# A change to a kernel

A Trainium2 kernel in raw Bass. Each change is traced through the code before it is run; then its result is given, and at the end why.

## The inputs

From the reference program:

~~~python
D_MODEL = 2048
BATCH = 1
SEQ = 256
DEPTH = 1
CHUNK = 64
H_A = 8
DK_A = 128
DV_A = 128
D_A = H_A * DK_A
H_B = 8
DH_B = 128
D_B = H_B * DH_B
N_PAST_CHUNKS = 8
BAND = N_PAST_CHUNKS + 1
REL_FUTURE = CHUNK - 1
REL_PAST = 2 * CHUNK - 1
N_REL = REL_FUTURE + REL_PAST + 1
D_FF = -(-8 * D_MODEL // (3 * 256)) * 256
N_IN = 4 * D_A + 3 * D_B + 2 * D_MODEL
EPS = 1e-6
HEAD_DIM = 128
MIX_WIDTH = D_MODEL
NSA_HEADS = MIX_WIDTH // 2 // HEAD_DIM
NSA_KV_GROUPS = 2
NSA_HPG = NSA_HEADS // NSA_KV_GROUPS
MOBA_HEADS = MIX_WIDTH // 2 // HEAD_DIM
CMP_LEN = 32
CMP_STRIDE = 16
CMP_HIDDEN = HEAD_DIM
SEL_LEN = 64
SEL_TOPK = 16
WINDOW = 512
MOBA_BLOCK = 256
MOBA_TOPK = 3
D_FF_2 = 4 * D_MODEL
ROPE_THETA = 10000.0
NSA_Q_CHUNK = 64
MOBA_Q_CHUNK = 16
NSA_Q_W = NSA_HEADS * HEAD_DIM
NSA_KV_W = NSA_KV_GROUPS * HEAD_DIM
NSA_GATE_W = 3 * NSA_HEADS
MOBA_W = MOBA_HEADS * HEAD_DIM
IN_WIDTHS = (NSA_Q_W,) + (NSA_KV_W,) * 6 + (NSA_GATE_W, MOBA_W, MOBA_W, MOBA_W)
def setup_inputs(seed=0):
    out = dict(first_inputs(seed))
    for name, value in second_inputs(seed + 1).items():
        if name != "x":
            out[name + "_2"] = value
    return out
def setup_inputs(seed=0):
    import zlib
    import numpy as np
    out = dict(_drawn_inputs(seed))
    spreads = {}
    factors = {'b_gate': 8.0,
     'norm_mix': 5.456,
     'norm_ffn': 15.317,
     'hgrn_lb_logits': 2.867,
     'hgrn_out_gain': 7.875,
     'q_gain': 8.0,
     'k_gain': 8.0,
     'rel_bias': 22.733,
     'b_ada_2': 12.529,
     'pre_norm_mix_2': 47.143,
     'post_norm_mix_2': 200.0,
     'cmp_k_pos_2': 64.0,
     'cmp_v_pos_2': 165.602,
     'pre_norm_ffn_2': 200.0,
     'post_norm_ffn_2': 200.0,
     'cmp_k_w1_2': 4.017,
     'cmp_k_w2_2': 4.114,
     'cmp_v_w1_2': 3.511,
     'cmp_v_w2_2': 2.873}
    for name, (base, spread) in spreads.items():
        noise = np.random.default_rng([zlib.crc32(name.encode()), seed]).standard_normal(out[name].shape)
        drawn = base * np.exp(spread * noise) if base else spread * noise
        out[name] = __import__('jax').numpy.asarray(drawn.astype(out[name].dtype))
    for name, factor in factors.items():
        out[name] = (out[name] * factor).astype(out[name].dtype)
    return out
~~~

## The kernel

This version passes the check below. Parts that the changes do not touch are left out, as marked.

~~~python
from contextlib import ExitStack
import numpy as np
import concourse.bass as bass
from concourse import mybir
F32 = mybir.dt.float32
F32R = mybir.dt.float32r
U8 = mybir.dt.uint8
ACT = mybir.ActivationFunctionType
ALU = mybir.AluOpType
AX = mybir.AxisListType
ds = bass.ds
P = 128
T = 256
TT = T // P
D = 2048
KT = D // P
H = 8
# ... lines 18 to 27 left out
SCALE = float(P) ** -0.5
# ... lines 29 to 31 left out
KU = 2
GCOL = 512
# ... lines 34 to 36 left out
GT = GCOL // P
# ... lines 38 to 54 left out
N_PAIRED = 7
EXT = 384
# ... lines 57 to 126 left out
def build(nc, A, out, scratch):
    with ExitStack() as ctx:
# ... lines 129 to 131 left out
        def S(name):
            if name not in sems:
                sems[name] = ctx.enter_context(nc.semaphore(name))
            return sems[name]
# ... lines 136 to 144 left out
        arena = sb("arena", [P, 11 * BLK + BLK // 2])
# ... lines 146 to 161 left out
        acc = ctx.enter_context(nc.psum_tensor("acc", [P, 2, 2 * GCOL], F32))
        W = ctx.enter_context(nc.psum_tensor("W", [P, 4, 512], F32))
        Wf = W[:].rearrange("p a b -> p (a b)")
        def blk(i, n=1):
            return arena[:, i * BLK:int((i + n) * BLK)]
# ... lines 167 to 170 left out
        def V(name, n=1, at=0):
            return col[:, COLS[name] + at:COLS[name] + at + n]
# ... lines 173 to 188 left out
        mT = tiles(blk(0, 2))
# ... lines 190 to 194 left out
        TH = H * P
# ... lines 196 to 213 left out
        def tokens(ap):
            return ap.rearrange("p (t n) -> p t n", t=TT)
# ... lines 216 to 219 left out
        def bank(x, i, j):
            return x[32 * i:32 * i + 32, j * 256:(j + 1) * 256]
        def cols(ap, c):
            return ap[:, :, c * GCOL:(c + 1) * GCOL]
        X = tokens(blk(2, 2))
        gtmp = blk(4, 0.5)
        gt2 = tokens(gtmp)
        act32 = blk(5)
        junk = blk(6).rearrange("p (c t n) -> p c t n", c=2, t=TT)
        O = tokens(blk(0, 2))
        OB = tokens(blk(8, 2))
        rowB = blk(7)
        h32 = tiles(blk(4, 2))
        turned = Wf[:, 0:2 * GCOL]
        UP = [acc[:, (PHASES["ffn2"][1] + h) % 2] for h in range(2)]
        DOWN = [Wf[:, 0:2 * GCOL], Wf[:, 2 * GCOL:], UP[0], UP[1]]
# ... lines 236 to 241 stand in the diff
        vwin = arena[:, 2560:3072].rearrange("p (t n) -> p t n", t=TT)
        cx = blk(9)
        cxp = [y[:].rearrange("p a b -> p (a b)")[:, 0:60 * CMP_LEN].rearrange("p (l e c) -> p l e c", e=2, c=30)
               for y in (yH, yL)]
        hidP = W[0:60, 3, 0:256].rearrange("p (k n) -> p k n", k=2)
        hidS = W[:, 3, 256:316].rearrange("p (k c) -> p k c", k=2)
# ... lines 248 to 255 left out
        roped = [tokens(b[:, 0:1024]) for b in turns]
        swung = [tokens(b[:, 1024:2048]) for b in turns]
# ... lines 258 to 310 left out
        def _(sp):
            pl = Place()
            def load(src, shape=None, split=True):
# ... lines 314 to 316 left out
                dst = raw[:, s].rearrange("p (k n) -> p k n", k=shape or KU)
                sp.dma_start(dst, src).then_inc(landed[s], 16)
                pl.u += 1
                if split and pl.follows():
                    m, k0 = (pl.a + pl.oa) * GT + pl.j // 2, pl.j % 2 * UW
# ... lines 322 to 325 left out
            def group(w, c0, units, k0=0):
                for u in range(units):
                    load(wv[w][:, k0 + u * KU:k0 + (u + 1) * KU, c0:c0 + GCOL])
# ... lines 329 to 334 left out
            sp.dma_start(col[:], A["cols"]).then_inc(S("cols_in"), 16)
            for u in range(8):
                src = A["xT"].rearrange("(k p) t -> p k t", p=P)[:, KU * u:KU * (u + 1)]
                sp.dma_start(x0[:, KU * u:KU * (u + 1)], src).then_inc(S(f"x_in{u}"), 16)
# ... lines 339 to 439 left out
            for t in range(TT):
                for c in range(4):
                    sp.wait_ge(S("x_done"), 4 * t + c + 1)
                    sp.dma_start(out[t * P:(t + 1) * P, c * GCOL:(c + 1) * GCOL], cols(X, c)[:, t]).then_inc(S("stored"), 16)
            sp.wait_ge(S("stored"), 128)
        @block.gpsimd
        def _(pool):
            def gate_bias(n):
                src = bass.AP(A["b_gate"].tensor, n * GCOL, [[0, P], [1, GCOL]])
                pool.dma_start(brow[n], src).then_inc(S(f"bias_in{n % 2}"), 16)
# ... lines 450 to 464 left out
            src = bass.AP(scratch.tensor, 0, [[1, P], [EXT, H], [1, T]])
            pool.dma_start(tiles(HK), src).then_inc(S("hk_in"), 16)
# ... lines 467 to 472 left out
            pool.dma_start(X, A["x"].rearrange("(t p) n -> p t n", p=P)).then_inc(S("x_again"), 16)
# ... lines 474 to 495 left out
        def _(act):
            pl = Place()
            def hi():
# ... lines 499 to 502 left out
                act.activation(whi[:, v], raw[:, s], ACT.Copy).then_inc(S("w_hi"), 1)
# ... lines 504 to 507 left out
            def group(units=8, hooks={}, begin=0):
                for u in range(begin, units):
                    hi()
                    if u in hooks:
                        hooks[u]()
                pl.g += 1
# ... lines 514 to 526 left out
            def root(k):
                act.wait_ge(S("nm_tot"), k)
                act.activation(rs[:, k], tot, ACT.Sqrt, bias=epsc, scale=1.0 / D).then_inc(S("nm_root"), 1)
            def norm_hi(k, c, h32):
                act.wait_ge(S("h_ready"), 4 * (k - 1) + c + 1)
                act.activation(hH[:, 4 * c:4 * c + 4], h32[:, 4 * c:4 * c + 4], ACT.Copy).then_inc(S("h_hi"), 1)
            def modulated(index, shift):
                for u in range(8):
                    if u in (4, 6):
                        hi()
                    for j in (2 * u, 2 * u + 1):
                        act.wait_ge(S("h_mod"), 16 * (index - 2) + j + 1)
# ... lines 539 to 550 left out
                def run():
                    act.wait_ge(S(f"x_rows{t}"), 16)
                    act.activation(blk(6 + t), xn0[:, t], ACT.Square, accum_out=tot[:, t:t + 1]).then_inc(S("x_sq"), 1)
                return run
            def first_root():
                act.wait_ge(S("tables_in"), 16)
                act.wait_ge(S("x_sq"), TT)
                act.activation(rs[:, 0], tot, ACT.Sqrt, bias=epsc, scale=1.0 / D).then_inc(S("nm_root"), 1)
# ... lines 559 to 561 left out
            def evac_sig(g, v, dst, sem):
                def run():
                    if g == 0:
                        act.wait_ge(S("rs0_in"), 1)
                    a = tokens(full(g, v))
                    for t in range(TT):
                        ins = act.activation(dst[:, t], a[:, t], ACT.Sigmoid, scale=rs[:, 0, t:t + 1])
                    ins.then_inc(S(sem), 1)
                return run
            def evac_copy(g, v, dst, sem, scaled=True):
                def run():
                    a = tokens(full(g, v))
                    if scaled:
                        for t in range(TT):
                            ins = act.activation(dst[:, t], a[:, t], ACT.Identity, scale=rs[:, 0, t:t + 1])
                    else:
                        ins = act.activation(dst, a, ACT.Copy)
                    ins.then_inc(S(sem), 1)
                return run
            def q_copy(i):
                def run():
                    act.wait_ge(S("fq_turn"), 2 + i + 1)
                    src = acc[:, i].rearrange("p (h t s) -> p t h s", h=GT, t=TT)
                    for t in range(TT):
                        ins = act.activation(by_tile(qa, t, slice(GT * i, GT * (i + 1))), src[:, t], ACT.Copy)
                    ins.then_inc(S("q_in"), 1)
# ... lines 588 to 592 left out
            def level_exp(l):
                def run():
                    act.wait_ge(S("c_diff"), l)
                    k, q = dec[:, 0:TH], dec[:, TH:2 * TH]
                    src = q if l < N_PAIRED else Cb[:, TH:2 * TH]
                    act.activation(k, k, ACT.Exp, scale=-1.0)
                    act.activation(q, src, ACT.Exp).then_inc(S("c_exp"), 1)
                return run
            def values_copy():
                act.wait_ge(S("i_mm"), 1)
                act.activation(iav[:, 1], Wf[:, 1024:2048], ACT.Copy).then_inc(S("i_in"), 1)
# ... lines 604 to 623 left out
            hv = lambda b, i: halfv(tokens(b), i)
# ... lines 625 to 640 left out
            def off_copy():
                act.wait_ge(S("lvl"), N_PAIRED + 1)
                act.activation(reversed_last(off.rearrange("p (h s) -> p h s", h=H)), Wf[:, 0:TH].rearrange("p (h s) -> p h s", h=H), ACT.Copy)\
                   .then_inc(S("off_in"), 1)
            def head_square(k):
                def run():
                    src = (ob, qb, kb)[k]
                    if k == 0:
                        act.wait_ge(S("o_mm"), 1)
                        act.wait_ge(S("ext_out"), 16)
                        act.activation(ob, Wf, ACT.Copy).then_inc(S("o_in"), 1)
                        act.wait_ge(S("o_in"), 1)
                    else:
                        act.wait_ge(S("hn_sum"), k)
                        act.wait_ge(S("qk_in"), 4)
                    act.activation(Cb, src, ACT.Square).then_inc(S("hn_sq"), 1)
                return run
            def head_root(k):
                def run():
                    act.wait_ge(S("hn_sum"), k + 1)
                    act.activation(rr[:, 0], rr[:, 2], ACT.Sqrt, bias=epsc, scale=1.0 / P).then_inc(S("hn_root"), 1)
                return run
            def ya_hi():
                act.wait_ge(S("hn_turn"), 1)
                for h in range(H):
                    ins = act.activation(yH[:, h], Wf[:, h * T:(h + 1) * T], ACT.Identity, scale=V("out_gain", 1, h))
                ins.then_inc(S("y_hi"), 1)
            def head_copy(k):
                def run():
                    x, g = ((qb, q_scale), (kb, V("k_gain")))[k - 1]
                    act.wait_ge(S("hn_turn"), k + 1)
                    act.activation(backward(x) if k == 1 else x.rearrange("p (j t) -> p j t", t=P),
                                   Wf.rearrange("p (j t) -> p j t", t=P), ACT.Identity, scale=g).then_inc(S("hn_done"), 1)
                return run
            def gate_sig(n, dst):
                def run():
                    act.wait_ge(S("gate_lin"), n + 1)
                    x = cols(dst, n % 4)
                    act.activation(x, x, ACT.Sigmoid).then_inc(S("gate_in"), 1)
# ... lines 680 to 686 left out
            def att(n, n0, n1):
                if n0 <= n - 3 < n1 and jobs[n - 3][7]:
                    kind, q, k, vs, y, head, fst, lst, gt = jobs[n - 3]
                    act.wait_ge(S("att_pv"), n - 3 + 1)
                    src = W[:, 3, (head % 2) * T:(head % 2 + 1) * T].rearrange("p (j t) -> p j t", t=P)
                    act.activation(backward(y) if kind == "bias" else y.rearrange("p (j t) -> p j t", t=P), src, ACT.Copy)\
                       .then_inc(S("att_y"), 1)
                    if n - 3 in pair_of:
# ... lines 695 to 700 left out
                        act.activation(pair_dst(p, (yH, yH, hH)), pair_src(p), ACT.Copy).then_inc(S("pair_hi"), 1)
                if n0 <= n - 2 < n1:
# ... lines 703 to 707 left out
                    act.activation(pt2[:, m % 2, 0:width], W[:, 2, 0:width], ACT.Copy).then_inc(S("att_pt"), 1)
                if n0 <= n < n1:
                    kind = jobs[n][0]
                    act.wait_ge(S("att_neg"), n + 1)
                    for t, (a, b) in enumerate(parts(kind)):
                        p = sb3[:, n % 3, a:b]
                        ins = act.activation(p, p, ACT.Exp, bias=stat[:, 1, n % 3, t:t + 1],
                                             scale=1.0 if kind == "bias" else SCALE,
# ... lines 716 to 729 left out
            def merged_hi(c):
                act.wait_ge(S("w_used"), PHASES["proj_b"][0])
                act.wait_ge(S("m_turn"), c + 1)
                act.activation(hH[:, 4 * c:4 * c + 4], tiles(turned), ACT.Copy).then_inc(S("m_hi"), 1)
# ... lines 734 to 749 left out
                hi()
            pl.g += 1
            def square_x1(c):
                def run():
                    act.wait_ge(S("x1"), c + 1)
                    token_square(1, c, X)
# ... lines 756 to 780 stand in the diff
            hi_x1(2)()
            hi()
            square_x1(3)()
            hi()
            evac_x1(3)()
            hi_x1(3)()
            root(1)
            G1 = PHASES["ffn1"][1]
            def ffn_sig(g, vpos):
                act.wait_ge(S("w_used"), vpos)
                a = tokens(acc[:, g % 2])
                for t in range(TT):
                    ins = act.activation(gt2[:, t], a[:, t], ACT.Sigmoid, scale=rs[:, 1, t:t + 1])
                ins.then_inc(S("ff_sig"), 1)
            def product_hi(q):
                act.activation(in_banks(yH[:, q]), by_bank(gated_turned), ACT.Copy).then_inc(S("ff_hi"), 1)
            def shift(i, n):
                for b in range(i, i + n):
                    ins = act.activation(bank(gated_turned, b % 4, b // 4), bank(banked, b // 4, b % 4), ACT.Copy)
                if i + n == 16:
                    ins.then_inc(S("ff_moved"), 1)
            def ffn1(begin, down, n):
                if down:
                    pl.phase("ffn1")
                    for u in range(12):
                        hi()
                        if u == 4:
                            act.wait_ge(S("ff_bank"), n)
# ... lines 809 to 817 left out
                if down:
                    act.wait_ge(S("ff_moved"), n)
                    act.wait_ge(S("w_used"), pl.v + pl.ov - 13)
                    product_hi(slice(0, GT))
# ... lines 822 to 832 left out
            act.wait_ge(S("ff_bank"), 11)
            shift(0, 16)
            act.wait_ge(S("ff_moved"), 11)
            product_hi(slice(GT, 2 * GT))
# ... lines 837 to 840 left out
            for c, ahead in enumerate((0, 2, 1, 1)):
# ... lines 842 to 844 left out
                token_square(2, c, X, TT if c < 3 else 1)
# ... lines 846 to 848 left out
            act.activation(wgh, wg, ACT.Copy).then_inc(S("wg_hi"), 1)
            def values(g, v, dst):
                def run():
                    act.wait_ge(S("w_used"), v)
                    act.activation(dst, tokens(acc[:, g % 2])[:, :, T:], ACT.Copy).then_inc(S("kv_in"), 1)
                return run
            def headed(e, g, dst, width=1024):
                def run():
                    act.wait_ge(S("rope_turn"), e + 1)
                    act.activation(dst, acc[:, g % 2, 0:width], ACT.Copy).then_inc(S("headed"), 1)
# ... lines 859 to 862 left out
            def row_copy(n):
                def run():
                    act.wait_ge(S("row_mm"), n + 1)
                    act.activation(rowT, W[0:KT, 2, 0:P], ACT.Copy).then_inc(S("row_sb"), 1)
                return run
            group(hooks={3: values(gg, v2 + 8, roped[0][:, :, T:]), 6: headed(0, gg, blk(0, 0.5)), 7: row_copy(0)})
            def x_hi(kind):
                def run():
                    act.wait_ge(S("cx"), kind + 1)
                    src = cx[:, kind * 1024:kind * 1024 + 960].rearrange("p (l c) -> p l c", c=30)
                    act.activation(cxp[kind][:, :, 0], src, ACT.Copy).then_inc(S("cx_hi"), 1)
                return run
            def also(*fs):
                return lambda: [f() for f in fs]
            group(hooks={5: x_hi(0), 6: also(headed(1, gg + 1, qn[:, 0:1024]), x_hi(1))})
# ... lines 878 to 880 left out
            def gates_rows():
                act.wait_ge(S("gates_mm"), 1)
                act.activation(gateT, W[0:2 * N_GATE, 2, 0:T], ACT.Copy).then_inc(S("gates_rows"), 1)
# ... lines 884 to 887 left out
            def kvc_copy():
                act.wait_ge(S("cmp_kv"), 1)
                act.activation(kcT.rearrange("p g c -> p (g c)"), W[:, 0, 0:2 * P], ACT.Copy)
                act.activation(vcm.rearrange("p g c -> p (g c)"), W[:, 0, 2 * P:4 * P], ACT.Copy)\
# ... lines 892 to 949 left out
                def run():
                    act.wait_ge(S("o_sum"), c + 1)
                    token_square(3, c, O)
# ... lines 953 to 987 left out
            def turned_hi(n, h, dst):
                act.wait_ge(S("f2_turn"), 2 * n - 1 + h)
                act.activation(dst[:, 4 * h:4 * h + 4], tiles(act_turned[h]), ACT.Copy).then_inc(S("f2_hi"), 1)
# ... lines 991 to 1063 left out
        def _(pe):
# ... lines 1065 to 1067 left out
            def group(units, xh, xl, free, k0=0, ready=None, mid=None, hooks={}, a=None, tile=None):
# ... lines 1069 to 1071 left out
                for u in range(units):
# ... lines 1073 to 1075 left out
                    def products(x, w, start, stop):
                        for k in range(KU):
# ... lines 1078 to 1080 left out
                            first = start and u == 0 and k == 0
# ... lines 1082 to 1100 left out
            def halved_group(units, xh, xl, free, ready=None, a=None):
# ... lines 1102 to 1104 left out
                for t in range(TT):
                    for u in range(units):
                        v = (pl.v + u) % NSPLIT
                        def products(x, w, start, stop):
                            for k in range(KU):
                                kt = u * KU + k
                                first = start and u == 0 and k == 0
# ... lines 1112 to 1127 left out
            def h_ready(index, part):
                def run(u):
                    if u % 2 == 0:
                        pe.wait_ge(S(part), 4 * (index - 1) + u // 2 + 1)
                return run
            def turn(src, ps, sem):
# ... lines 1134 to 1136 left out
                ins.then_inc(S(sem), 1)
            def row_turn(n, a):
                def run():
                    pe.wait_ge(S("row_cols"), n + 1)
                    pe.transpose(W[0:KT, 2, 0:P], modA[:, a], ident).then_inc(S("row_mm"), 1)
# ... lines 1142 to 1145 left out
            def modulated(index, k, rs_count, odd, summed, warm):
                def chunk(c):
                    def run():
                        pe.wait_ge(S(summed[0]), summed[1][c])
                        if c >= 2:
                            pe.wait_ge(S("h_mod"), 16 * (index - 2) + 4 * (c - 2) + 4)
                        turn(cols(X, c), odd if c % 2 else turned, "h_turn")
# ... lines 1153 to 1164 left out
            def mod_ready(index):
                def run(u):
                    pe.wait_ge(S("h_mod_lo"), 8 * (index - 2) + u + 1)
                return run
            def mod_tile(index):
                def run(kt):
                    pe.wait_ge(S("h_mod_hi"), 16 * (index - 2) + kt + 1)
# ... lines 1172 to 1207 left out
            def fq_turn(e):
                def run():
                    pe.wait_ge(S("sig_f" if e < 2 else "q_silu"), e % 2 + 1)
                    for m in range(GT):
                        for t in range(TT):
                            ins = pe.transpose(acc[:, e % 2, m * T + t * P:m * T + (t + 1) * P],
                                               fq[e % 2][:, t, m * P:(m + 1) * P], ident)
                    ins.then_inc(S("fq_turn"), 1)
                return run
            def head_turn(k):
                def run():
                    pe.wait_ge(S("hn_in"), k + 1)
                    if k == 1:
                        pe.wait_ge(S("y_lo"), 1)
                    if k == 2:
                        pe.wait_ge(S("hn_done"), 1)
                    x = tokens((ob, qb, kb)[k])
                    for h in range(H):
                        for t in range(TT):
                            ins = pe.transpose(Wf[:, h * T + t * P:h * T + (t + 1) * P], x[:, t, h * P:(h + 1) * P], ident)
                    ins.then_inc(S("hn_turn"), 1)
# ... lines 1229 to 1278 left out
            def also(*fs):
                return lambda: [f() for f in fs]
# ... lines 1281 to 1285 left out
            group(8, hH, hL, (), ready=x_ready)
# ... lines 1287 to 1310 left out
            def pair_ready(first):
                def run(u):
                    pe.wait_ge(S("pair_lo"), first + u + 1)
                return run
            for i in range(4):
                group(4, yH, yL, (("gate_lin", 3 + i) if i < 2 else ("pa_in", i - 1),), ready=y_ready,
# ... lines 1317 to 1321 left out
            def turn_merged(c):
                def run():
                    pe.wait_ge(S("merged"), c + 1)
                    if c:
                        pe.wait_ge(S("m_lo"), c)
                    turn(cols(M, c), turned, "m_turn")
                return run
            for i in range(4):
                group(4, yH, yL, (("gate_lin", 7 + i) if i < 2 else ("pb_in", i - 1),), ready=pair_ready(0),
                      hooks={2: turn_merged(i - 1)} if i else {})
            def merged_ready(u):
                if u % 2 == 0:
# ... lines 1334 to 1347 stand in the diff
                group(8, hH, hL, free[0:1], ready=None if down else h_ready(1, "h_hi"),
                      mid=None if down else h_ready(1, "h_lo"), hooks=hooks)
                group(8, hH, hL, free[1:2])
                if down:
                    down1(n, (("ff_g", n + 1), ("ff_act", n + 1)))
            def down1(n, free, last=False):
                pe.wait_ge(S("ff_lo"), n)
                for g in range(4):
                    group(2, yH, yL, free[g:g + 1] if g < 2 else (("ff_sum", (n - 1) * 4 + g - 1),),
                          k0=GT if last else 0)
            ffn1(0, (("x1", 3), ("x1", 4)), False, hooks={1: lambda: turn_x1(3)})
            ffn1(1, (("ff_g", 1), ("ff_act", 1)), True)
# ... lines 1360 to 1365 left out
            def rope_turn(e, g, heads=GT):
                def run():
                    pe.wait_ge(S("roped"), e + 1)
                    for m in range(heads):
                        for t in range(TT):
                            ins = pe.transpose(acc[:, g % 2, m * T + t * P:m * T + (t + 1) * P],
                                               roped[e][:, t, m * P:(m + 1) * P], ident)
                    ins.then_inc(S("rope_turn"), 1)
# ... lines 1374 to 1421 left out
            hooks = {u: also(cmp_unit(u // 4, u % 4), also_sel.get(u, lambda: None)) for u in range(8)}
# ... lines 1423 to 1428 left out
            for j in range(6):
# ... lines 1430 to 1433 left out
                if j == 5:
# ... lines 1435 to 1438 left out
                    hooks[7] = also(hooks[7], slot(n, N_B, N_N))
# ... lines 1440 to 1447 left out
            for i, at in enumerate(((2, 3), (0, 2, 3), (0, 2, 3), (0, 2, 3))):
# ... lines 1449 to 1452 left out
                group(4, yH, yL, frees[i:i + 1], ready=pair_ready(4), hooks=hooks)
# ... lines 1454 to 1456 left out
            for i in range(3):
                group(4, hH, hL, frees[i:i + 1], ready=pair_ready(8))
            halved_group(4, hH, hL, frees[3:4], ready=pair_ready(8))
            later3 = modulated(3, 4, 3, acc[:, (PHASES["ffn2"][1] + 1) % 2], ("x_mix", (5, 6, 7, 8)), (14, 8, 8))
            def down2(n, free, hooks={}, last=False):
                pe.wait_ge(S("f2_lo"), 2 * n)
                for g in range(3 if last else 4):
                    group(4, hH if last else yH, hL if last else yL, free[g], hooks=hooks.get(g, {}), a=DOWN[g])
                if last:
                    halved_group(4, hH, hL, free[3], a=DOWN[3])
            def ffn2(n):
                pl.phase("ffn2")
                first, second = ("f2_sum", 4 * n - 5) if n > 1 else ("f2_relu", 1), ("f2_sum", 4 * n - 4) if n > 1 else ("f2_relu", 2)
                group(8, hH, hL, (first,), a=UP[0])
# ... lines 1471 to 1481 left out
        def _(dve):
# ... lines 1483 to 1509 left out
            def modulation(n, c0, c1, staged):
# ... lines 1511 to 1515 left out
                then(dve.tensor_tensor(mod[:, c0:c1], mod[:, c0:c1], V("b_ada", c1 - c0, c0), ALU.add))
            def scaled(a, gain, scale, add):
                return dve.scalar_tensor_tensor(out=modA[:, a], in0=mod[:, scale:scale + 16], scalar=add,
                                                in1=V(gain, 16), op0=ALU.add, op1=ALU.mult)
            def group(units=8, hooks={}, begin=0):
                for u in range(begin, units):
                    lo()
                    if u in hooks:
                        hooks[u]()
                pl.g += 1
            def token_total(k):
                dve.wait_ge(S("nm_sq"), 4 * k)
                dve.tensor_reduce(tot, ssq[:].rearrange("p c t -> p t c"), AX.X, ALU.add).then_inc(S("nm_tot"), 1)
            def token_rstd(k):
                dve.wait_ge(S("nm_root"), k + 1)
                dve.reciprocal(rs[:, k], rs[:, k]).then_inc(S("rs_in"), 1)
                dve.wait_ge(S("rs_in"), k)
            def h_low(index, h32, c):
                dve.wait_ge(S("h_hi"), 4 * (index - 1) + c + 1)
                q = slice(4 * c, 4 * c + 4)
                dve.tensor_tensor(hL[:, q], h32[:, q], hH[:, q].bitcast(F32), ALU.subtract).then_inc(S("h_lo"), 1)
# ... lines 1537 to 1543 stand in the diff
                                                 scalar=modA[:, a, j:j + 1], in1=rsrow,
                                                 op0=ALU.mult, op1=ALU.mult).then_inc(S("h_mod"), 1)
                def low(u):
                    dve.wait_ge(S("h_mod_hi"), 16 * (index - 2) + 2 * u + 2)
                    for j in (2 * u, 2 * u + 1):
                        ins = dve.scalar_tensor_tensor(out=hL[:, j], in0=h32[:, j], scalar=mod[:, shift + j:shift + j + 1],
                                                       in1=hH[:, j].bitcast(F32), op0=ALU.add, op1=ALU.subtract)
                    ins.then_inc(S("h_mod_lo"), 1)
                if index == 2:
                    token_total(k)
                    token_rstd(k)
                dve.wait_ge(S("rs_turn"), index - 1)
# ... lines 1556 to 1559 left out
                if index == 3:
# ... lines 1561 to 1566 left out
                if index == 3:
# ... lines 1568 to 1579 left out
            def x_low(u):
                dve.wait_ge(S("x_hi"), u + 1)
                for j in (2 * u, 2 * u + 1):
                    ins = dve.scalar_tensor_tensor(out=hL[:, j], in0=x0[:, j], scalar=V("norm_mix", 1, j),
# ... lines 1584 to 1591 left out
            l0, l1 = V("lb", H), V("lb", H, H)
# ... lines 1593 to 1603 left out
            def bounds():
                then(dve.tensor_scalar(q_scale, V("q_gain"), SCALE, None, ALU.mult))
# ... lines 1606 to 1620 left out
            def forget(i):
                def run():
                    dve.wait_ge(S("fq_turn"), i + 1)
                    f = Cb.rearrange("p (t h s) -> p t h s", t=TT, h=H)
                    heads = slice(GT * i, GT * (i + 1))
                    for h in range(4):
                        ins = dve.tensor_scalar(f[:, :, 4 * i + h], tokens(acc[:, i, h * T:(h + 1) * T]),
# ... lines 1628 to 1647 left out
            def silu(i, g, dst, signal, done):
                def run():
                    dve.wait_ge(S(signal), i + 1)
                    for t in range(TT):
                        ins = dve.scalar_tensor_tensor(out=dst[:, t], in0=tokens(acc[:, g % 2])[:, t],
                                                       scalar=rs[:, 0, t:t + 1], in1=dst[:, t],
                                                       op0=ALU.mult, op1=ALU.mult)
                    ins.then_inc(S(done), 1)
# ... lines 1656 to 1658 left out
            def silu_g(i):
                return silu(i, 6 + i, tokens(ga)[:, :, i * GCOL:(i + 1) * GCOL], "sig_g", "g_in")
# ... lines 1661 to 1667 left out
            def take(l):
# ... lines 1669 to 1672 left out
                for t in range(TT):
                    if l:
                        dims = [[P, H], [2 * b, P // (2 * b)], [1, b]]
                        at = t * b
                        dst = strided(ST, TH + P - 1, [[P, H], [-2 * b, P // (2 * b)], [-1, b]]) if t else strided(ST, b, dims)
                        mask = strided(lmask[:, (l + 1) * P:(l + 2) * P], at, [[0, H]] + dims[1:])
                    else:
                        dims = [[P, H], [1, P]]
                        at = t * TH
                        dst = by_tile(ST, t)
# ... lines 1683 to 1697 left out
                def run():
                    take(l - 1)
                    diff(l)
                return run
            def decayed(l):
                def run():
                    dve.wait_ge(S("c_exp"), l + 1)
                    k, q = dec[:, 0:TH], dec[:, TH:2 * TH]
                    if l < N_PAIRED:
                        b = 1 << l
                        k, q = packed(k, b), packed(q, b)
                        dve.tensor_tensor(k, k, earlier(ka, b), ALU.mult)
                        dve.tensor_tensor(q, q, later(qa, b), ALU.mult).then_inc(S("c_done"), 1)
                    else:
                        dve.tensor_tensor(k, k, ka[:, 0:TH], ALU.mult)
                        dve.tensor_tensor(q, q, qa[:, TH:2 * TH], ALU.mult).then_inc(S("c_done"), 1)
                return run
            def also(*fs):
                return lambda: [f() for f in fs]
# ... lines 1717 to 1730 left out
            def head_reduce(k):
                def run():
                    dve.wait_ge(S("hn_sq"), k + 1)
                    if k:
                        dve.wait_ge(S("hn_root"), k)
                    dve.tensor_reduce(rr[:, 2], Cb.rearrange("p (j d) -> p j d", d=P), AX.X, ALU.add)\
                       .then_inc(S("hn_sum"), 1)
                return run
            def head_apply(k):
                def run():
                    dve.wait_ge(S("hn_root"), k + 1)
                    then(dve.reciprocal(rr[:, 1], rr[:, 0]))
                    x = (ob, qb, kb)[k].rearrange("p (j d) -> p j d", d=P)
                    if k == 0:
                        then(dve.tensor_tensor(ob, ob, ga, ALU.mult))
                    dve.tensor_tensor(x, x, rr[:, 1].unsqueeze(2).to_broadcast([P, 2 * H, P]), ALU.mult)\
                       .then_inc(S("hn_in"), 1)
                return run
            def ya_low():
                dve.wait_ge(S("y_hi"), 1)
                for h in range(H):
                    ins = dve.scalar_tensor_tensor(out=yL[:, h], in0=Wf[:, h * T:(h + 1) * T], scalar=V("out_gain", 1, h),
                                                   in1=yH[:, h].bitcast(F32), op0=ALU.mult, op1=ALU.subtract)
                ins.then_inc(S("y_lo"), 1)
            def gate_lin(n, dst):
                def run():
# ... lines 1757 to 1762 left out
                    for t in range(TT):
                        ins = dve.scalar_tensor_tensor(out=cols(dst, n % 4)[:, t], in0=tokens(acc[:, g % 2])[:, t],
# ... lines 1765 to 1812 left out
            def by_gate_a(i):
                def run():
                    m = cols(M, i)
                    dve.wait_ge(S("gate_in"), i + 1)
                    dve.wait_ge(S("w_used"), PHASES["proj_a"][0] + 4 * (i + 1))
                    dve.tensor_tensor(m, m, tokens(acc[:, (PHASES["proj_a"][1] + i) % 2]), ALU.mult).then_inc(S("pa_in"), 1)
                return run
            def by_gate_b(i):
                def run():
                    g, m = cols(sgb, i), cols(M, i)
                    dve.wait_ge(S("gate_in"), i + 5)
                    dve.wait_ge(S("w_used"), PHASES["proj_b"][0] + 4 * (i + 1))
                    dve.tensor_tensor(g, g, tokens(acc[:, (PHASES["proj_b"][1] + i) % 2]), ALU.mult).then_inc(S("pb_in"), 1)
                    dve.wait_ge(S("pb_in"), i + 1)
                    dve.wait_ge(S("pa_in"), i + 1)
                    dve.tensor_tensor(m, m, g, ALU.add).then_inc(S("merged"), 1)
# ... lines 1829 to 1837 left out
            def merged_low(c):
                q = slice(4 * c, 4 * c + 4)
                dve.wait_ge(S("m_hi"), c + 1)
                dve.tensor_tensor(hL[:, q], tiles(turned), hH[:, q].bitcast(F32), ALU.subtract).then_inc(S("m_lo"), 1)
            group(4, hooks={3: gate_lin(7, sgb)})
            group(4, hooks={3: by_gate_b(0)})
            for i in range(2, 4):
                group(4, hooks={2: lambda: merged_low(i - 2), 3: by_gate_b(i - 1)})
            def add_x(i):
                def run():
                    if i == 0:
                        dve.wait_ge(S("x_again"), 16)
# ... lines 1850 to 1856 stand in the diff
            lo(1)
            by_gate_b(3)()
            lo(1)
            merged_low(3)
            lo(3)
            pl.g += 1
            for i in range(1, 4):
                hooks = {3: add_x(i - 1)}
                if i == 3:
                    hooks[6] = lambda: h_low(1, mT, 0)
# ... lines 1867 to 1869 left out
            h_low(1, mT, 1)
            lo()
            h_low(1, mT, 2)
            lo()
            add_x(3)()
            lo()
            h_low(1, mT, 3)
            token_total(1)
            lo(2)
            token_rstd(1)
            def product_low(n, q=slice(0, GT)):
# ... lines 1881 to 1892 stand in the diff
                x = cols(X, g)
                dve.tensor_tensor(x, x, tokens(acc[:, (PHASES["ffn1"][1] + g) % 2]), ALU.add).then_inc(S("ff_sum"), 1)
            def ffn1(n, begin, before, down):
                here = lambda: pl.v + pl.ov
                if down and not begin:
                    pl.phase("ffn1")
                if before:
# ... lines 1900 to 1906 left out
                def gated(dst, a, sem):
                    for t in range(TT):
                        ins = dve.scalar_tensor_tensor(out=dst[:, t], in0=tokens(a)[:, t], scalar=rs[:, 1, t:t + 1],
                                                       in1=gt2[:, t], op0=ALU.mult, op1=ALU.mult)
                    ins.then_inc(S(sem), 1)
# ... lines 1912 to 1914 left out
                lo(3)
                if down:
                    product_low(n)
                lo(1)
                if not down:
                    pl.phase("ffn1")
                lo(4)
# ... lines 1922 to 1928 stand in the diff
                    lo(2)
                    add_down(1, n, here() - 4)
            ffn1(0, 6, False, False)
            ffn1(1, 4, False, True)
            with dve.Fori(0, 9) as i:
                pl.enter(i, 32, 24, 6, 1)
                ffn1(i + 2, 0, True, True)
            pl.leave(9, 32, 24, 6, 1)
            add_down(2, 10, pl.v - 2)
            product_low(11, slice(GT, 2 * GT))
# ... lines 1939 to 1953 left out
            last = cols(X, 3)[:, 1]
# ... lines 1955 to 1959 left out
            def rotated(e, g, v, heads=GT):
                def run():
                    dve.wait_ge(S("w_used"), v)
                    if e in (0, 3, 4):
                        dve.wait_ge(S("kv_in"), (0, 3, 4).index(e) + 1)
# ... lines 1965 to 1969 left out
                    tab = lambda name: tokens(rope[name]).unsqueeze(2).to_broadcast([P, TT, heads, P])
                    a, r, w = h(tokens(acc[:, g % 2])), h(roped[e]), h(swung[e])
# ... lines 1972 to 1977 left out
            def blocks(kind):
                def run():
                    dve.wait_ge(S("headed"), 1)
                    base = arena[:, 0:1]
                    src = bass.AP(base.tensor, base.offset + kind * 2 * T,
                                  [list(base.ap[0]), [1, CMP_LEN], [T, 2], [CMP_STRIDE, N_CMP]])
                    pos = V("v_pos" if kind else "k_pos", CMP_LEN)
                    pos = bass.AP(pos.tensor, pos.offset, [list(pos.ap[0]), [1, CMP_LEN], [0, 2], [0, N_CMP]])
                    o = cx[:, kind * 1024:kind * 1024 + 960].rearrange("p (l g c) -> p l g c", g=2, c=N_CMP)
                    dve.tensor_tensor(o, src, pos, ALU.add).then_inc(S("cx"), 1)
                return run
            def blocks_low(kind):
                def run():
                    src = cx[:, kind * 1024:kind * 1024 + 960].rearrange("p (l c) -> p l c", c=30)
                    dve.wait_ge(S("cx_hi"), kind + 1)
                    dve.tensor_tensor(cxp[kind][:, :, 1], src, cxp[kind][:, :, 0].bitcast(F32), ALU.subtract)\
                       .then_inc(S("cx_lo"), 1)
# ... lines 1995 to 2017 left out
            group(hooks={3: also(hidden_rows, rotated(3, gg + 3, v2 + 39, 2)), 5: hidden})
            pl.phase("moba")
            n = N_B
            for j in range(6):
# ... lines 2022 to 2025 left out
                if j == 0:
                    hooks[3] = also(rotated(4, gg + 4, v2 + 48, 2), hooks[3])
# ... lines 2028 to 2046 left out
            def wo_add(i):
                def run():
                    dve.wait_ge(S("wo_in"), i + 1)
                    dve.wait_ge(S("w_used"), PHASES["wo"][0] + 16 + 4 * (i + 1))
                    o = cols(O, i)
                    dve.tensor_tensor(o, o, tokens(acc[:, (PHASES["wo"][1] + i) % 2]), ALU.add).then_inc(S("o_sum"), 1)
                return run
            def by_row(c, summed, rows):
                def run():
                    dve.wait_ge(S(summed[0]), summed[1] + c + 1)
                    dve.wait_ge(S("row_in"), 16 * rows)
                    r = rowB[:, c * GCOL:(c + 1) * GCOL].unsqueeze(1).to_broadcast([P, TT, GCOL])
                    dve.tensor_tensor(cols(OB, c), cols(O, c), r, ALU.mult).then_inc(S("by_row"), 1)
# ... lines 2060 to 2069 left out
            def half_sum(t):
                dve.wait_ge(S("w_used") if t else S("first_half"), used if t else 4)
                o = cols(O, 3)[:, t]
                dve.tensor_tensor(o, o, tokens(acc[:, (PHASES["wo"][1] + 3) % 2])[:, t], ALU.add).then_inc(S("o_half"), 1)
                dve.wait_ge(S("o_half"), t + 1)
                dve.tensor_tensor(cols(OB, 3)[:, t], o, rowB[:, 3 * GCOL:4 * GCOL], ALU.mult).then_inc(S("by_row"), 1)
            def half_total(t):
                dve.tensor_reduce(tot[:, t:t + 1], ssq[:, :, t], AX.X, ALU.add).then_inc(S("half_tot"), 1)
            def half_rstd(k, t, n, sem="half_rs"):
                dve.wait_ge(S("half_root"), n)
                return dve.reciprocal(rs[:, k, t:t + 1], rs[:, k, t:t + 1]).then_inc(S(sem), 1)
# ... lines 2081 to 2108 left out
            def block_turns(src, dst, at, n, sem):
# ... lines 2110 to 2115 left out
                if at + n == 16:
                    ins.then_inc(S(sem), 1)
            def square(i, n):
                dve.wait_ge(S("f2_relu"), 2 * n + i + 1)
                dve.tensor_tensor(act32[:, i * 1024:(i + 1) * 1024], gtmp, gtmp, ALU.mult).then_inc(S("f2_act"), 1)
# ... lines 2121 to 2129 left out
            def add_down2(g, n, v):
# ... lines 2131 to 2136 left out
                dve.tensor_tensor(o, o, tokens(DOWN[g]), ALU.add).then_inc(S("f2_sum"), 1)
# ... lines 2138 to 2197 left out
            for t in range(TT):
# ... lines 2199 to 2205 left out
                dve.tensor_reduce(tot[:, t:t + 1], ssq[:, :, t], AX.X, ALU.add).then_inc(S("half_tot"), 1)
# ... lines 2207 to 2216 left out
def kernel(**inputs):
# ... lines 2218 to 2236 left out
    A = {n: nc.dram_tensor(f"in_{n}", a.shape, mybir.dt.from_np(a.dtype), kind="ExternalInput").ap()
         for n, a in arrays.items()}
    out = nc.dram_tensor("out", (T, D), F32, kind="ExternalOutput").ap()
    scratch = nc.dram_tensor("bias_ext", (H, EXT), F32, kind="Internal").ap()
# ... lines 2241 to 2243 left out
~~~

## The check

Each version is built for the chip and then run in the instruction-level simulator with its race detector on. The run must end, and the outputs must be finite and agree with the reference within bounds. A version can fail by a data race, a semaphore race, a deadlock, NaN or inf, wrong values, a read of memory that it has not written, or a refusal by the build. The simulator fills memory that was never written with NaN and refuses most reads of bytes that still belong to an earlier tile.

## Change 1, to the kernel above

~~~diff
--- before.py
+++ after.py
@@ -236,6 +236,7 @@
         banked = act32[:, 1024:2048]
         gated_turned = blk(8)[:, 0:1024]
         act_turned = [blk(10)[:, h * 1024:(h + 1) * 1024] for h in range(2)]
+        x_banked = [blk(4)[:, 1024:2048], blk(5)[:, 1024:2048]]
         kvc = tiles(blk(0, 0.5))
         ksel, kwin = tiles(arena[:, 1024:1536]), tiles(arena[:, 1536:2048])
         vsel = arena[:, 2048:2560].rearrange("p (t n) -> p t n", t=TT)
@@ -756,25 +757,40 @@
                 return run
             def evac_x1(c):
                 def run():
-                    act.wait_ge(S("h_turn"), c + 1)
-                    if c == 0:
-                        act.wait_ge(S("m_lo"), 4)
-                    for m in range(4):
+                    act.wait_ge(S("x_moved") if c < 2 else S("h_turn"), c + 1 if c < 2 else c - 1)
+                    moved = gated_turned.rearrange("p (a m t c) -> p m t a c", a=4, m=GT, c=32)
+                    for m in range(GT):
                         j = 4 * c + m
-                        ins = act.activation(mT[:, j], turned[:, m * T:(m + 1) * T], ACT.Identity,
-                                             scale=V("norm_ffn", 1, j))
+                        o, x = mT[:, j], turned[:, m * T:(m + 1) * T]
+                        if c < 2:
+                            o, x = o.rearrange("p (t a c) -> p t a c", t=TT, c=32), moved[:, m]
+                        ins = act.activation(o, x, ACT.Identity, scale=V("norm_ffn", 1, j))
                     ins.then_inc(S("h_ready"), 1)
+                return run
+            def shift_x1(c, first, count):
+                def run():
+                    if first == 0:
+                        act.wait_ge(S("x_bank"), c + 1)
+                    for b in range(first, first + count):
+                        ins = act.activation(bank(gated_turned, b % 4, b // 4), bank(x_banked[c], b // 4, b % 4), ACT.Copy)
+                    if first + count == 16:
+                        ins.then_inc(S("x_moved"), 1)
                 return run
             def hi_x1(c):
                 def run():
                     act.wait_ge(S("w_used"), PHASES["out"][0] + 24 + 2 * c + 2)
                     norm_hi(1, c, mT)
                 return run
-            for i in range(1, 4):
-                hooks = {4: square_x1(i - 1), 6: evac_x1(i - 1)}
-                if i == 3:
-                    hooks |= {5: hi_x1(0), 7: hi_x1(1)}
-                group(hooks=hooks)
+            def also(*fs):
+                return lambda: [f() for f in fs]
+            group(hooks={4: also(square_x1(0), shift_x1(0, 0, 2)), 5: shift_x1(0, 2, 2), 6: shift_x1(0, 4, 2),
+                         7: shift_x1(0, 6, 2)})
+            group(hooks={0: shift_x1(0, 8, 2), 1: shift_x1(0, 10, 2), 2: shift_x1(0, 12, 2),
+                         3: also(shift_x1(0, 14, 2), evac_x1(0)), 4: also(square_x1(1), shift_x1(1, 0, 2)),
+                         5: shift_x1(1, 2, 2), 6: shift_x1(1, 4, 2), 7: shift_x1(1, 6, 2)})
+            group(hooks={0: shift_x1(1, 8, 2), 1: shift_x1(1, 10, 2), 2: shift_x1(1, 12, 2),
+                         3: also(shift_x1(1, 14, 2), evac_x1(1)), 4: square_x1(2), 5: hi_x1(0), 6: evac_x1(2),
+                         7: hi_x1(1)})
             pl.phase("ffn1_first")
             hi()
             hi()
@@ -1334,14 +1350,14 @@
                     pe.wait_ge(S("m_lo"), u // 2 + 1)
             def turn_x1(c):
                 pe.wait_ge(S("x1"), c + 1)
-                if c == 0:
+                if c == 2:
                     pe.wait_ge(S("m_lo"), 4)
-                if c:
+                else:
                     pe.wait_ge(S("h_ready"), c)
                 turn(cols(X, c), turned, "h_turn")
             pl.phase("out")
             for i in range(4):
-                hooks = {3: lambda: turn_x1(i - 1)} if i else {1: turn_merged(3)}
+                hooks = {0: {1: turn_merged(3)}, 3: {3: lambda: turn_x1(2)}}.get(i, {})
                 group(8, hH, hL, (("pb_in", 3 + i) if i < 2 else ("x1", i - 1),), ready=merged_ready, hooks=hooks)
             def ffn1(n, free, down, hooks={}):
                 pl.phase("ffn1" if down else "ffn1_first")
@@ -1537,7 +1553,7 @@
             def modulated(k, index, a, shift, odd):
                 rsrow = blk(0)[:, 0:T]
                 def evac(u):
-                    dve.wait_ge(S("h_turn"), 4 * (index - 1) + u // 2 + 1)
+                    dve.wait_ge(S("h_turn"), 4 * (index - 2) + 2 + u // 2 + 1)
                     ps = odd if u // 2 % 2 else turned
                     for j in (2 * u, 2 * u + 1):
                         dve.scalar_tensor_tensor(out=h32[:, j], in0=ps[:, j % 4 * T:(j % 4 + 1) * T],
@@ -1850,7 +1866,15 @@
                     dve.wait_ge(S("w_used"), PHASES["out"][0] + 8 * (i + 1))
                     x = cols(X, i)
                     dve.tensor_tensor(x, x, tokens(acc[:, (PHASES["out"][1] + i) % 2]), ALU.add).then_inc(S("x1"), 1)
-                return run
+                    if i < 2:
+                        bank_turn(cols(X, i), x_banked[i], ("x1", i + 1), "x_bank")
+                return run
+            def bank_turn(src, dst, ready, sem):
+                dve.wait_ge(S(ready[0]), ready[1])
+                for t in range(TT):
+                    x = src[:, t].rearrange("p (m j f) -> p j m f", j=4, f=32)
+                    ins = dve.transpose(dst.rearrange("p (j m t c) -> p t j m c", j=4, t=TT, c=32)[:, t], x)
+                ins.then_inc(S(sem), 1)
             pl.phase("out")
             lo(3)
             merged_low(2)
@@ -1881,12 +1905,6 @@
                 dve.wait_ge(S("ff_hi"), n)
                 dve.tensor_tensor(in_banks(yL[:, q]), by_bank(gated_turned), in_banks(yH[:, q].bitcast(F32)), ALU.subtract)\
                    .then_inc(S("ff_lo"), 1)
-            def bank_turn(src, dst, ready, sem):
-                dve.wait_ge(S(ready[0]), ready[1])
-                for t in range(TT):
-                    x = tokens(src)[:, t].rearrange("p (m j f) -> p j m f", j=4, f=32)
-                    ins = dve.transpose(dst.rearrange("p (j m t c) -> p t j m c", j=4, t=TT, c=32)[:, t], x)
-                ins.then_inc(S(sem), 1)
             def add_down(g, n, v):
                 dve.wait_ge(S("w_used"), v)
                 dve.wait_ge(S("ff_sum"), (n - 1) * 4 + g) if not isinstance(n, int) or (n - 1) * 4 + g > 0 else None
@@ -1922,7 +1940,7 @@
                 dve.wait_ge(S("w_used"), here() - 4)
                 dve.wait_ge(S("ff_g"), n + 1)
                 gated(tokens(act32[:, 0:1024]), acc[:, (PHASES["ffn1"][1] + 1) % 2], "ff_act")
-                bank_turn(act32[:, 0:1024], banked, ("ff_act", n + 1), "ff_bank")
+                bank_turn(tokens(act32[:, 0:1024]), banked, ("ff_act", n + 1), "ff_bank")
                 if down:
                     lo(2)
                     add_down(0, n, here() - 4)
~~~

### Trace

1. Hunks in order.
 - Names: `x_banked`, the second halves of `blk(4)` and `blk(5)`; the latter is the same bytes as `banked`.
 - ACT: `evac_x1` waits `x_moved` for c < 2 and `h_turn` otherwise. New `shift_x1` copies `x_banked[c]` to `gated_turned`, which is `blk(8)[:, 0:1024]`. The group hooks are respread.
 - PE: `turn_x1` runs only for c = 2 and c = 3, writing `turned` (banks 0 and 1 of W).
 - DVE `modulated`: the `h_turn` base moves from 4*(index-1) to 4*(index-2)+2.
 - DVE `add_x`: calls `bank_turn` for i < 2. The moved `bank_turn` now takes a source already split by token, and its ffn1 caller is adapted.

2. Do the `h_turn` counts match? Index 1 now gives 2 increments, from `turn_x1(2)` and `turn_x1(3)`. `evac_x1(2)` waits for c-1 = 1 and `evac_x1(3)` for 2. Index 2 then waits for 3, 4, 5, 6 and gets them from its four turns, and index 3 waits for 7 to 10. The counts agree. The printed ACT and PE parts of `modulated` use `h_mod`, not `h_turn`. Lines 539 to 550 are left out.

3. Is `turned` free when PE writes it? Its last earlier content is merged chunk 3, read by ACT (`m_hi` 4) and then by DVE `merged_low(3)`, which waits `m_hi` and raises `m_lo` to 4. `turn_x1(2)` waits `m_lo` 4. `turn_x1(3)` waits `h_ready` 3, raised by the last activation of `evac_x1(2)`. ACT is strict FIFO, so its four reads are over. No bank overlap remains.

4. Values of the bank transpose, for X chunk c, tile t, token 32a+k, feature 128m+32j+r. The source view `(m j f) -> j m f` goes through 32x32 blocks, so the partition becomes 32a+r and the column (j, m, t, k) of sizes 4, 4, 2, 32, in all 1024. `bank(x_banked, b // 4, b % 4)` takes a = b//4, j = b%4. The target `bank(gated_turned, b % 4, b // 4)` puts it at partition 32j+r, columns a*256 + (m, t, k). First b=0: a=0, j=0. Middle b=6: partitions 32 to 63 of the source, j=2, go to partitions 64 to 95, columns 256 to 511. Last b=15: a=3, j=3.

5. Does `evac_x1` undo that layout? `"p (a m t c) -> p m t a c"` with a=4, m=4, c=32 leaves t=2. `moved[:, m]` is [P, 2, 4, 32], and `o` is `mT[:, j]` split as (t a c), token 128t+32a+k. Partition 32j+r is the feature inside tile 4c+m, which is what `V("norm_ffn", 1, j)` expects. Equal shapes, three free dims, both in SBUF: right values and legal operands.

6. Are the source views right? `cols(X, i)` has shape [P, TT, 512] and `src[:, t]` is 512 wide, so m=4. The old caller now passes `tokens(act32[:, 0:1024])`, the same view that used to be formed inside. `bank_turn` is defined before the first hook runs `add_x`. It reads bytes just written on DVE. The Trainium skill, on the Vector engine page, says the DRAIN after every DVE op does not make such a read safe; `dve.wait_ge(S(ready[0]), ready[1])` with ("x1", i+1) supplies the semaphore.

7. ACT reading its own writes: all 16 copies must land before `evac_x1`. The increment sits on b=15, and `evac_x1(0)` waits `x_moved` 1, `evac_x1(1)` waits 2. The pieces run 0, 2, ..., 14, each of 2, so each `x_moved` rise comes once per chunk.

8. Reusing `gated_turned`: `shift_x1(1, 0, 2)` follows `evac_x1(0)` on ACT with no semaphore between. This is a write after a read on one engine. The Trainium skill gives ACT as strict FIFO, and the earlier instruction has consumed its input before the later one writes; no stale read can result. The next writer, ffn1's `shift`, is on ACT as well.

9. Who else holds `blk(8)` and the halves of `blk(4)` and `blk(5)`? The places of `M` and `sgb` are left out. Suppose either lies there. `by_gate_b(3)` on DVE precedes `add_x(0)`. PE's `turn_merged(3)` reads `M` in out group 0 at unit 1, and `add_x(0)` waits `w_used` of out+8, which PE raises later in its in-order stream. `bank_turn` follows, and ACT's writes wait `x_bank` 1. So even overlapping places are ordered. X in blocks 2 and 3, mT in 0 and 1, and gt2 in the first half of 4 are disjoint. The `junk` buffer is block 6.

10. The dropped `m_lo` 4 wait in `evac_x1(0)`: it writes mT columns 0 to 1023. `merged_low` reads `turned` and `hH`, not mT. If `M` lies under mT, its last PE read is ordered as in step 9, through `w_used`, `x1`, `x_bank`, `x_moved`. PE waited `m_lo` 4 before finishing out group 0 anyway (`merged_ready`, u = 6). Nothing was lost.

11. The second buffer against `banked`: ffn1(0) writes `banked` on DVE. The last ACT read of `x_banked[1]` is in the last out group, hook 3. DVE has since waited `h_hi` in `h_low(1, mT, 1)`, raised by later ACT work at hook 7. Ordered.

12. Deadlock? ACT group 1, hook 4, waits `x1` 1 and `x_bank` 1. DVE gives them at its group 1, hook 3, after lo(0..3), needing hi(0..3), PE group 0 and `x_again` 16. Middle: group 2, hook 4 waits `x_bank` 2, with DVE at hook 3 waiting `w_used` 16, PE group 1, whose hi pieces were all issued. Last group: hook 3 needs only earlier shifts; hook 4 waits `x1` 3; hook 5 waits `w_used` 26 and `h_ready` 1; hook 6 waits `h_turn` 1, which PE raises after unit 3 once `x1` is 3; hook 7 waits `w_used` 28 and `h_ready` 2. DVE `h_low(1, mT, 0)` at hook 6 needs `h_hi` 1 from ACT hook 5, which needs no DVE unit beyond lo 3. `turn_x1(3)` needs `x1` 4 and `h_ready` 3, both reached without ffn1. No cycle.

13. Weighing: counts, layout, reuse and progress all close. The riskiest new access is ACT writing `gated_turned` in block 8 while the gate buffers' places are unseen; `act.wait_ge(S("x_bank"), c + 1)`, behind `add_x`'s `w_used` wait, closes it. The remaining doubt is the unseen lines that may use `h_turn` or `bank_turn`. The forecast is a pass.

Verdict before the run: it passes the check (chance of passing: 85 in 100).

### Result

The version failed with a data race.

~~~text
RaceCondition: Single-core race (core 0)
WRITE(arena) without proper synchronization with prior op READ(arena) which is Activation instruction #388, but this WRITE is only synchronized with Activation instructions through #387.
Prior Instruction I-3546 : ACT Activation wait:S[x_moved]>=1 out=[dt.float32@arena_set:[[23552, 128], [1, 256]]] in=[dt.float32@arena_set+16384:[[23552, 128], [32, 2], [256, 4], [1, 32]], 0, dt.float32@col_set+16:[[282, 128], [1, 1]], 0] func=ActivationFunctionType.Identity 
Current Instruction I-3557 : ACT Activation wait:S[x_bank]>=2 out=[dt.float32@arena_set+16384:[[23552, 32], [1, 256]]] in=[dt.float32@arena_set+11264:[[23552, 32], [1, 256]], 0, 1, 0] func=ActivationFunctionType.Copy 
~~~

## Why change 1 failed

Another version passed the same check. Against the failing version:

~~~diff
--- before.py
+++ after.py
@@ -771,6 +771,8 @@
                 def run():
                     if first == 0:
                         act.wait_ge(S("x_bank"), c + 1)
+                        if c:
+                            act.wait_ge(S("h_ready"), c)
                     for b in range(first, first + count):
                         ins = act.activation(bank(gated_turned, b % 4, b // 4), bank(x_banked[c], b // 4, b % 4), ACT.Copy)
                     if first + count == 16:
~~~

The pair is printed. I-3546 is the m = 0 activation of `evac_x1(0)`: it waits `x_moved` ≥ 1 and reads `gated_turned` at 16384 (block 8), steps 32, 256 and 1. I-3557 is the b = 0 copy of `shift_x1(1, 0, 2)`: it waits `x_bank` ≥ 2, reads `x_banked[1]` at 11264 and writes columns 0 to 255 of `gated_turned` on partitions 0 to 31.

Nothing the copy has waited for covers that read. `x_moved` 1 covers ACT through the b = 15 copy, likely #387. DVE raises `x_bank` 2 after its unit 3, which at most proves `hi()` of ACT's unit 3, issued before `evac_x1(0)`.

The deciding rule is the message's: an ACT activation's write over bytes an earlier ACT activation reads needs a wait or an explicit drain showing that read complete; ACT's queue order does not count.

The repair's `act.wait_ge(S("h_ready"), c)` under `if c:` waits for `h_ready` 1, raised by the last (m = 3) activation of `evac_x1(0)`. That orders all four reads, a real cure under this rule.

On a chip (not run) harm is unlikely: ScalarE is strict FIFO, the skill measures about 93 ns of overlap between back-to-back ACTIVATEs, and `hi()` and `square_x1(1)` stand between.

The trace in hindsight. Step 8 visited the exact pair, `evac_x1(0)` against `shift_x1(1, 0, 2)`, and saw "no semaphore between". It then closed on strict FIFO, assuming that issue order satisfies the race detector, and that the earlier instruction "has consumed its input". Step 6 had demanded a semaphore for a same-engine dependence on DVE, so the two steps used different standards.

Printed code pointed the other way: before the change the reads of `evac_x1` came from `turned`, and PE's `if c:` with `pe.wait_ge(S("h_ready"), c)` held the next overwrite until they were complete. Chunks 0 and 1 moved to `gated_turned`, and no `h_ready` wait moved with them. The ACT code also waits on its own `o_in` before rereading `ob`.

Step 13 repeats the error where it says that reuse closes: the `x_bank` wait it cites concerns the gate buffers, and it says nothing of ACT's reads in `evac_x1(0)`.

Step 2 also misreads a line, without effect on the result: the printed PE part of `modulated` does use `h_turn`, in `turn(cols(X, c), odd if c % 2 else turned, "h_turn")`.

To carry over. When a change moves a reused staging buffer from one filled by another engine to one filled and drained by the same engine, look for the completion wait that guarded the old reuse and require one on the new overwrite. Under this race detector, ACT's FIFO order does not replace it.
